# A change to a kernel

A Trainium2 kernel in raw Bass. Each change is traced through the code before it is run; then its result is given, and at the end why.

## The inputs

From the reference program:

~~~python
D_MODEL = 1024
BATCH = 1
SEQ = 256
DEPTH = 4
CHUNK = 64
Q_BLOCK = 128
HEAD_DIM = 64
FOX_HEADS = D_MODEL // HEAD_DIM
DIFF_HEADS = D_MODEL // (2 * HEAD_DIM)
ROT_DIM = HEAD_DIM // 4
ROPE_THETA = 500000.0
CONV_WIDTH = 31
D_FF = ((8 * D_MODEL // 3 + 127) // 128) * 128
N_MIXERS = 3
N_FOX = (DEPTH + 2) // 3
N_CONV = (DEPTH + 1) // 3
N_DIFF = DEPTH // 3
EPS = 1e-6
kernel_name = 'hybrid_fox_conformer_diffattn_trunk'
~~~

The reference program's inputs, by name, type and shape:

~~~text
x: float32 [1, 256, 1024]
positions: int32 [1, 256]
norm_ffn1: float32 [4, 1024]
norm_mix: float32 [4, 1024]
norm_ffn2: float32 [4, 1024]
ffn1_w_gate: float32 [4, 1024, 2816]
ffn1_w_up: float32 [4, 1024, 2816]
ffn1_w_down: float32 [4, 2816, 1024]
ffn2_w_gate: float32 [4, 1024, 2816]
ffn2_w_up: float32 [4, 1024, 2816]
ffn2_w_down: float32 [4, 2816, 1024]
fox_w_in: float32 [2, 1024, 3088]
fox_b_f: float32 [2, 16]
fox_q_gain: float32 [2, 64]
fox_k_gain: float32 [2, 64]
fox_w_out: float32 [2, 1024, 1024]
conv_w_pw1: float32 [1, 1024, 2048]
conv_b_pw1: float32 [1, 2048]
conv_w_dw: float32 [1, 31, 1024]
conv_b_dw: float32 [1, 1024]
conv_ln_g: float32 [1, 1024]
conv_ln_b: float32 [1, 1024]
conv_w_pw2: float32 [1, 1024, 1024]
conv_b_pw2: float32 [1, 1024]
diff_w_in: float32 [1, 1024, 3072]
diff_q_gain: float32 [1, 64]
diff_k_gain: float32 [1, 64]
diff_lambda_q1: float32 [1, 64]
diff_lambda_k1: float32 [1, 64]
diff_lambda_q2: float32 [1, 64]
diff_lambda_k2: float32 [1, 64]
diff_sub_gain: float32 [1, 128]
diff_w_out: float32 [1, 1024, 1024]
~~~

## The kernel

This version passes the check below. Parts that the changes do not touch are left out, as marked.

~~~python
import math
from contextlib import ExitStack
import concourse.bass as bass
from concourse import mybir
# ... lines 5 to 10 stand in the diff
P = 128
DEPTH = 4
SEQ = 256
D = 1024
KT = D // P
D_FF = ((8 * D // 3 + 127) // 128) * 128
PAIRS = D_FF // 256
HEAD = 64
FOX_HEADS = D // HEAD
GROUPS = D // 256
TAPS = 31
# ... lines 22 to 27 stand in the diff
TWO_PI_1, TWO_PI_2 = 6.28125, 1.9350051879882812e-3
TWO_PI_3 = 2.0 * math.pi - TWO_PI_1 - TWO_PI_2
MIXERS = ["fox", "conv", "diff"]
PHASES = [k for i in range(DEPTH) for k in ("ffn", MIXERS[i % 3], "ffn")]
BLOCKS = {"ffn": 3 * PAIRS, "fox": 4 * GROUPS, "conv": 3 * GROUPS, "diff": 4 * GROUPS}
NORM_COL = 0
PW1_COL = NORM_COL + 3 * DEPTH * KT
DW_B_COL = PW1_COL + 16
LN_G_COL = DW_B_COL + KT
LN_B_COL = LN_G_COL + KT
PW2_COL = LN_B_COL + KT
HEAD_COL = PW2_COL + KT
DW_COL = HEAD_COL + 7
VEC_COLS = DW_COL + TAPS * KT
def build_trunk(nc, A, out):
    phases = PHASES
# ... lines 44 to 50 left out
    with ExitStack() as ctx:
        def sb(name, shape, dt=F32):
            return ctx.enter_context(nc.sbuf_tensor("sb_" + name, shape, dt))
# ... lines 54 to 57 left out
        w_low = [sb(f"w_low{i}", [P, 2048], F32R) for i in range(RING)]
        xT = sb("xT", [P, KT, SEQ])
# ... lines 60 to 65 stand in the diff
        gate_silu = sb("gate_silu", [P, 512])
        gate_scaled = sb("gate_scaled", [P, 512])
        hidden = sb("hidden", [P, 512])
        h_high = [sb(f"h_high{i}", [P, 512], F32R) for i in range(2)]
        h_low = [sb(f"h_low{i}", [P, 512], F32R) for i in range(2)]
        q_raw, k_raw = sb("q_raw", [P, 512]), gate_scaled
        q_square, k_square = sb("q_square", [P, 512]), sb("k_square", [P, 512])
# ... lines 73 to 81 left out
        o_high = sb("o_high", [P, KT, SEQ], F32R)
        o_low = sb("o_low", [P, KT, SEQ], F32R)
        gate_w = sb("gate_w", [P, KT, FOX_HEADS])
        gate_w_high = sb("gate_w_high", [P, KT, FOX_HEADS], F32R)
        gate_w_low = sb("gate_w_low", [P, KT, FOX_HEADS], F32R)
        logit = sb("logit", [P, 2, FOX_HEADS])
        logit_abs = sb("logit_abs", [P, 2, FOX_HEADS])
# ... lines 89 to 97 stand in the diff
        ln_work = u_pad[:, :, TAPS - 1:]
        ln_inv = q_raw[:, 0:SEQ]
        ident = sb("ident", [P, P])
        ones = sb("ones", [P, P])
        ones_heads = sb("ones_heads", [P, P])
        upper = sb("upper", [P, P])
        causal = sb("causal", [P, 384])
# ... lines 105 to 119 stand in the diff
        fox_bias = sb("fox_bias", [P, 2 * FOX_HEADS])
        lam_rows = sb("lam_rows", [1, 4, HEAD])
# ... lines 122 to 126 left out
        bank = [ctx.enter_context(nc.psum_tensor(f"bank{i}", [P, 512], F32)) for i in range(8)]
        names = (
# ... lines 129 to 132 left out
            "x_turned vec_turned vec_copied small_done rope_step act_rope_step lam_step "
# ... lines 134 to 137 left out
            "o_copied o_sq_ready o_sum_done o_log_ready o_inv_ready o_normed lam_scaled "
            "gate_w_loaded gate_w_high_ready gate_w_low_ready logits_done logit_ready logit_parts log_f_ready "
# ... lines 140 to 146 stand in the diff
        def raw_uses(b, u=0, per=0):
            return 16 * (b // RING + 1) + u * (16 * per // RING)
        def pair(t):
            return t.rearrange("p (a n) -> p a n", a=2)
        def over_tokens(row, n=2):
            return row.unsqueeze(1).broadcast_to([P, n, SEQ])
# ... lines 153 to 159 stand in the diff
        block = ctx.enter_context(nc.Block())
        @block.sync
        def _(sp):
            def load(b, src, u=0, per=0):
                if b >= RING or not isinstance(u, int):
                    sp.wait_ge(S["low_ready"], b - RING + 1 + u * per)
                dst = raw[b % RING][:, :].rearrange("p (k n) -> p k n", k=src.shape[1])
                sp.dma_start(dst, src).then_inc(raw_landed[b % RING], 16)
            def columns(w, at):
                return w[:, bass.ds(at, 256)].rearrange("(k p) n -> p k n", p=P)
            def rows(w, at):
                return w[bass.ds(at, 256), :].rearrange("(f p) n -> p f n", p=P)
            for tt in range(2):
                sp.dma_start(by_token[tt], A["x"][0, tt * P:(tt + 1) * P, :]).then_inc(S["x_loaded"], 16)
            for i, kind in enumerate(phases):
                b, n, layer = starts[i], number(i), layer_of(i)
                if kind == "ffn":
                    which = "ffn1" if i % 3 == 0 else "ffn2"
                    wg, wu, wd = (A[f"{which}_w_{m}"][layer] for m in ("gate", "up", "down"))
                    def two_pairs(u):
                        for q in range(2):
                            at = u * 512 + (q + 1) * 256
# ... lines 182 to 212 left out
            for tt in range(2):
                sp.wait_ge(S["final_copied"], 2 * (tt + 1))
                sp.dma_start(out[0, tt * P:(tt + 1) * P, :], by_token[tt]).then_inc(S["out_stored"], 16)
            sp.wait_ge(S["out_stored"], 32)
        @block.gpsimd
        def _(pool):
# ... lines 219 to 221 left out
            pool.memset(ones[:, :], 1.0).then_inc(S["pool_consts"], 1)
            pool.memset(u_pad[:, :, 0:TAPS - 1], 0.0).then_inc(S["pool_consts"], 1)
# ... lines 224 to 228 left out
            done = 9
            for at in (0, 256):
# ... lines 231 to 233 left out
                pool.wait_ge(S["pool_consts"], done + 1)
                pool.memset(chunked[0:HEAD, at + HEAD:at + P], MASKED).then_inc(S["pool_consts"], 1)
                pool.wait_ge(S["pool_consts"], done + 2)
                done += 2
            for m in range(2):
# ... lines 239 to 256 stand in the diff
                return v.rearrange("a (t p) -> (a t) p", p=P)
            for kind, name in enumerate(("norm_ffn1", "norm_mix", "norm_ffn2")):
                act.dma_start(vec_rows[32 * kind:32 * kind + 32, 0, :], rows_of(A[name])).then_inc(S["vec_loaded"], 16)
            at = 0
            for name in ("conv_b_pw1", "conv_b_dw", "conv_ln_g", "conv_ln_b", "conv_b_pw2"):
                n = 16 if name == "conv_b_pw1" else 8
                act.dma_start(vec_rows[at:at + n, 1, :], rows_of(A[name])).then_inc(S["vec_loaded"], 16)
                at += n
            taps = rows_of(A["conv_w_dw"][0])
# ... lines 266 to 274 left out
            act.dma_start(head_rows[6:7, :], A["diff_sub_gain"]).then_inc(S["vec_loaded"], 16)
# ... lines 276 to 280 left out
            def split_high(b, u=0, per=0):
                if b >= n_blocks:
                    return
                act.wait_ge(raw_landed[b % RING], raw_uses(b, u, per))
                if b >= RING:
                    act.wait_ge(S["block_done"], b - RING + 1 + u * per)
                act.activation(w_high[b % RING][:, :], raw[b % RING][:, :], ACT.Copy).then_inc(S["high_ready"], 1)
            def boundary(i):
                col = NORM_COL + (i % 3) * DEPTH * KT + layer_of(i) * KT
                if i == 0:
                    act.wait_ge(S["vec_copied"], 5)
# ... lines 292 to 305 left out
            def ffn(i):
# ... lines 307 to 310 left out
                def high(p, u=0):
# ... lines 312 to 330 left out
            def attention(i):
# ... lines 332 to 341 left out
                def square(x, g, u):
                    src, dst = {"q": (q_raw, q_square), "k": (k_raw, k_square)}[x]
# ... lines 344 to 397 left out
                if fox:
                    act.wait_ge(S["gate_w_loaded"], 16 * (w + 1))
                    act.activation(gate_w_high[:, :, :], gate_w[:, :, :], ACT.Copy).then_inc(S["gate_w_high_ready"], 1)
# ... lines 401 to 403 left out
                    act.activation(logit_abs[:, :, :], logit_abs[:, :, :], ACT.Exp, scale=-1.0
                                   ).then_inc(S["logit_parts"], 1)
                    act.wait_ge(S["logit_parts"], 3 * w + 2)
                    act.activation(logit_abs[:, :, :], logit_abs[:, :, :], ACT.Ln, bias=ones[:, 0:1]
                                   ).then_inc(S["logit_parts"], 1)
# ... lines 409 to 415 stand in the diff
                g = GROUPS - 1
                e = b + 3 * GROUPS
                exps(0, g, 0)
                exps(1, g, 0)
                split_high(e + 2)
# ... lines 421 to 433 left out
            def conv(i):
                b = starts[i]
                for j in range(GROUPS):
                    split_high(b + 2 * j + 2)
                    split_high(b + 2 * j + 3)
                    act.wait_ge(S["conv_g_ready"], j + 1)
                    for m in range(2):
# ... lines 441 to 446 stand in the diff
                                   ).then_inc(S["centred_sq"], 1)
                act.wait_ge(S["var_done"], 1)
                act.activation(root[:, 0:SEQ], bank[5][:, 0:SEQ], ACT.Sqrt, scale=1.0 / D, bias=eps[:, :]
                               ).then_inc(S["ln_root_ready"], 1)
                e = b + 2 * GROUPS
                for T in range(4):
                    act.wait_ge(S["ln_scaled"], T + 1)
                    for t in (2 * T, 2 * T + 1):
                        act.activation(ln_work[:, t, :], y_conv[:, t, :], ACT.Silu,
                                       scale=vec[:, LN_G_COL + t:LN_G_COL + t + 1],
                                       bias=vec[:, LN_B_COL + t:LN_B_COL + t + 1]).then_inc(S["ln_silu"], 1)
# ... lines 458 to 464 stand in the diff
            split_high(0)
            act.wait_ge(S["lam_step"], 2)
# ... lines 467 to 477 left out
        def _(dve):
            def split_low(b, u=0, per=0):
                if b >= n_blocks:
                    return
                dve.wait_ge(S["high_ready"], b + 1 + u * per)
                dve.tensor_tensor(w_low[b % RING][:, :], raw[b % RING][:, :], w_high[b % RING][:, :].bitcast(F32),
                                  ALU.subtract).then_inc(S["low_ready"], 1)
            def wait_out_bank(i, T):
                if T < 3:
                    dve.wait_ge(S["out_bank_done"], 3 * (i - 1) + T + 1)
                else:
                    dve.wait_ge(S["block_done"], starts[i])
            def update_x(i, T):
                if i == 0:
                    dve.wait_ge(S["x_turned"], T + 1)
# ... lines 493 to 495 left out
                if phases[i - 1] == "conv":
                    for m in range(2):
                        t = 2 * T + m
                        ins = dve.scalar_tensor_tensor(xT[:, t, :], bank[T][:, m * SEQ:(m + 1) * SEQ],
# ... lines 500 to 506 left out
            def boundary(i):
                col = NORM_COL + (i % 3) * DEPTH * KT + layer_of(i) * KT
                def low(T):
# ... lines 510 to 562 left out
            def attention(i):
# ... lines 564 to 621 left out
                def combine(h, g, u):
# ... lines 623 to 631 left out
                    for qb, cols in enumerate((slice(0, P), slice(P, 384))):
                        dve.wait_ge(S["probs_half"], 2 * c + qb + 1)
                        ins = dve.scalar_tensor_tensor(scores[0][:, cols], scores[1][:, cols],
# ... lines 635 to 637 left out
                def values(j, u):
# ... lines 639 to 642 left out
                    for tt in range(2):
                        ins = dve.tensor_scalar(v_nat[:, tt, :], bank[2][:, tt * 256:(tt + 1) * 256],
                                                inv_rms[:, SEQ + tt:SEQ + tt + 1], None, ALU.mult)
                    ins.then_inc(S["v_ready"], 1)
                def o_part(g, u):
                    at = bass.ds(2 * (g + u), 2)
# ... lines 649 to 692 left out
                if fox:
                    dve.wait_ge(S["gate_w_high_ready"], w + 1)
                    dve.tensor_tensor(gate_w_low[:, :, :], gate_w[:, :, :], gate_w_high[:, :, :].bitcast(F32),
                                      ALU.subtract).then_inc(S["gate_w_low_ready"], 1)
                    dve.wait_ge(S["logits_done"], w + 1)
                    for tt in range(2):
                        dve.scalar_tensor_tensor(logit[:, tt, :], bank[6][:, 16 * tt:16 * tt + 16],
                                                 inv_rms[:, SEQ + tt:SEQ + tt + 1],
                                                 fox_bias[:, w * FOX_HEADS:(w + 1) * FOX_HEADS],
                                                 ALU.mult, ALU.add).then_inc(S["logit_ready"], 1)
                    dve.wait_ge(S["logit_ready"], 2 * w + 2)
                    dve.tensor_scalar(logit_neg[:, :, :], logit[:, :, :], 0.0, None, ALU.min
                                      ).then_inc(S["logit_neg_ready"], 1)
                    dve.wait_ge(S["logit_neg_ready"], w + 1)
# ... lines 707 to 717 stand in the diff
                mask_and_max(0, g, 0)
                mask_and_max(1, g, 0)
# ... lines 720 to 732 left out
                split_low(e + 3)
                split_low(e + 4)
# ... lines 735 to 745 stand in the diff
                                      over_tokens(inv_rms[:, 0:SEQ]), ALU.mult).then_inc(S["conv_g_ready"], 1)
                    dve.wait_ge(S["conv_a_ready"], j + 1)
                    dve.wait_ge(S["sigmoid_ready"], 2 * j + 2)
                    for m in range(2):
                        t = 2 * j + m
                        dve.scalar_tensor_tensor(u_pad[:, t, TAPS - 1:], gate_in[:, m * SEQ:(m + 1) * SEQ],
                                                 vec[:, PW1_COL + t:PW1_COL + t + 1],
# ... lines 753 to 775 stand in the diff
                dve.reciprocal(ln_inv[:, :], root[:, 0:SEQ]).then_inc(S["ln_inv_ready"], 1)
                dve.wait_ge(S["ln_inv_ready"], 1)
                for T in range(4):
                    dve.tensor_tensor(y_conv[:, 2 * T:2 * T + 2, :], y_conv[:, 2 * T:2 * T + 2, :],
                                      over_tokens(ln_inv[:, :]), ALU.mult).then_inc(S["ln_scaled"], 1)
                for T in range(4):
                    dve.wait_ge(S["o_high_ready"], o_before[i] + T + 1)
# ... lines 783 to 790 stand in the diff
            dve.memset(rope_rows[:, :, :], 0.0).then_inc(S["dve_consts"], 1)
            dve.wait_ge(S["dve_consts"], 3)
            half = ROT // 2
            per_head = rope_rows[:, :, :].rearrange("o r (h a c) -> o r h a c", h=2, c=half)
            for c in range(half):
                dve.memset(per_head[:, 0, :, 0:2, c], ROPE_THETA ** (-2.0 * c / ROT)).then_inc(S["dve_consts"], 1)
            dve.memset(per_head[:, 1, :, 0, :], -1.0).then_inc(S["dve_consts"], 1)
# ... lines 798 to 809 stand in the diff
                              ).then_inc(S["lam_step"], 1)
            dve.wait_ge(S["lam_step"], 1)
            dve.tensor_reduce(lam_sums[:, :], lam_products[:, :, :], AX.X, ALU.add).then_inc(S["lam_step"], 1)
            dve.wait_ge(S["vec_turned"], 1)
            for n, (col, width) in enumerate(((NORM_COL, 96), (PW1_COL, 48), (DW_COL, 124), (DW_COL + 124, 124),
                                              (HEAD_COL, 7))):
                at = [0, 96, 144, 268, 392][n]
                dve.tensor_copy(vec[:, col:col + width], bank[6][:, at:at + width]).then_inc(S["vec_copied"], 1)
            dve.wait_ge(S["vec_copied"], 5)
            for col, n, s in ((HEAD_COL, 2, fox_scale), (HEAD_COL + 4, 1, fox_scale), (HEAD_COL + 6, 1, 1.0 - lambda_init)):
                dve.tensor_scalar(vec[:, col:col + n], vec[:, col:col + n], s, None, ALU.mult
                                  ).then_inc(S["vec_copied"], 1)
# ... lines 822 to 838 left out
            dve.tensor_scalar(turns[:, :], turns[:, :], ROUND, None, ALU.subtract).then_inc(S["rope_step"], 1)
# ... lines 840 to 847 left out
            dve.tensor_scalar(sinT[:, :], sinT[:, :], rope_cols[:, 1:2], None, ALU.mult).then_inc(S["rope_step"], 1)
# ... lines 849 to 856 left out
            dve.wait_ge(S["vec_copied"], 8)
            for i, kind in enumerate(phases):
                boundary(i)
                {"ffn": ffn, "fox": attention, "diff": attention, "conv": conv}[kind](i)
# ... lines 861 to 867 stand in the diff
                    dve.wait_ge(S["final_turned"], n + 1)
                    dve.tensor_copy(by_token[tt][:, m * 512:(m + 1) * 512], bank[4 + n][:, :]
                                    ).then_inc(S["final_copied"], 1)
        @block.tensor
        def _(pe):
            def three_passes(dst, s_high, s_low, m_high, m_low, first, last, loose=False):
# ... lines 874 to 878 left out
            def columns_half(dst, b, n, fresh=None):
                high, low = (t[b % RING][:, :].rearrange("p (k n) -> p k n", k=KT) for t in (w_high, w_low))
                for k in range(KT):
                    if fresh is not None:
                        pe.wait_ge(S["xlow_ready"], 8 * fresh + k + 1)
                    cols = slice(n * P, (n + 1) * P)
                    ins = three_passes(dst[:, n * SEQ:(n + 1) * SEQ], high[:, k, cols], low[:, k, cols],
                                       x_high[:, k, :], x_low[:, k, :], k == 0, k == KT - 1)
                return ins
            def tokens_half(dst, b, tt):
                high, low = (t[b % RING][:, :].rearrange("p (k n) -> p k n", k=KT) for t in (w_high, w_low))
                toks = slice(tt * P, (tt + 1) * P)
                for k in range(KT):
                    ins = three_passes(dst[:, tt * 256:(tt + 1) * 256], x_high[:, k, toks], x_low[:, k, toks],
                                       high[:, k, :], low[:, k, :], k == 0, k == KT - 1)
                return ins
            def rows_block(b, m_high, m_low, first, last, u=0, per=0):
                wait_block(b, u, per)
                high, low = (t[b % RING][:, :].rearrange("p (f n) -> p f n", f=2) for t in (w_high, w_low))
                for d in range(KT):
                    for f in range(2):
                        cols = slice(d * P, (d + 1) * P)
                        ins = three_passes(bank[d // 2][:, (d % 2) * SEQ:(d % 2 + 1) * SEQ],
                                           high[:, f, cols], low[:, f, cols], m_high[:, f, :], m_low[:, f, :],
                                           first and d % 2 == 0 and f == 0, last and f == 1, True)
                    if last and d % 2 and d < KT - 1:
                        ins.then_inc(S["out_bank_done"], 1)
                ins.then_inc(S["block_done"], 1)
            def first_block(i, dst):
# ... lines 908 to 921 stand in the diff
                b, f = starts[i], number(i)
                def gate_up(which, p, u=0):
# ... lines 924 to 927 left out
                    columns_half(bank[4 + which], blk, 1).then_inc(S["block_done"], 1)
# ... lines 929 to 938 left out
                columns_half(bank[5], b + 1, 1).then_inc(S["block_done"], 1)
# ... lines 940 to 945 left out
            def attention(i):
# ... lines 947 to 949 left out
                def head_scores(m, g, u):
                    c = 16 * a + 4 * g + m + 4 * u
                    dst = bank[4 + m % 2]
                    if m == 0:
                        pe.wait_ge(S["q_ready"], 4 * a + g + u + 1)
                        pe.wait_ge(S["k_ready"], 4 * a + g + u + 1)
                        if fox:
                            pe.wait_ge(S["neg_cum_ready"], w + 1)
# ... lines 958 to 961 left out
                    tile, r = m // 2, slice(HEAD * (m % 2), HEAD * (m % 2) + HEAD)
                    for qb, cols, keys in ((0, slice(0, P), P), (1, slice(P, 384), SEQ)):
                        q = qT[r, tile * SEQ + qb * P:tile * SEQ + (qb + 1) * P]
# ... lines 965 to 971 stand in the diff
                    pe.wait_ge(S["probs_ready"], c + 1)
                    if m == 1 and not fox:
                        pe.wait_ge(S["probsT_ready"], c)
                    dst = bank[([6, 5, 6, 4] if fox else [6, 6])[m]]
                    for n in range(3):
                        ins = pe.transpose(dst[:, n * P:(n + 1) * P], scores[m % 2 if fox else 0][:, n * P:(n + 1) * P],
                                           ident[:, :])
                    ins.then_inc(S["probs_turned"], 1)
                def values(m, g, u):
# ... lines 981 to 986 left out
                    if fox:
                        r, at = slice(HEAD * (m % 2), HEAD * (m % 2) + HEAD), (m // 2) * SEQ
                        cols = slice(HEAD * m, HEAD * m + HEAD)
                    else:
                        r, at, cols = slice(0, P), m * SEQ, slice(P * m, P * m + P)
# ... lines 992 to 1011 left out
                def group(j, u=0):
# ... lines 1013 to 1046 left out
                    tokens_half(bank[2], v_blk, 1).then_inc(S["block_done"], 1)
# ... lines 1048 to 1062 left out
                def forget_gates():
                    pe.wait_ge(S["gate_w_low_ready"], w + 1)
                    for tt in range(2):
                        toks = slice(tt * P, (tt + 1) * P)
                        for k in range(KT):
                            ins = three_passes(bank[6][:, 16 * tt:16 * tt + 16], x_high[:, k, toks], x_low[:, k, toks],
# ... lines 1069 to 1083 stand in the diff
                    rows_block(b + 3 * GROUPS + n, o_high[:, 2 * n:2 * n + 2, :], o_low[:, 2 * n:2 * n + 2, :],
                               n == 0, n == GROUPS - 1)
                group(0)
                if fox:
                    cumulate()
                with pe.Fori(0, GROUPS - 1) as u:
# ... lines 1090 to 1093 left out
                pe.wait_ge(S["v_ready"], 4 * a + GROUPS)
# ... lines 1095 to 1116 left out
            def conv(i):
                b = starts[i]
                for j in range(2 * GROUPS):
# ... lines 1120 to 1122 left out
                    wait_block(b + j)
                    if j >= 4:
# ... lines 1125 to 1133 stand in the diff
                    ins = pe.matmul(bank[5][:, 0:SEQ], ones[:, :], ln_work[:, k, :], start=k == 0, stop=k == KT - 1)
                ins.then_inc(S["var_done"], 1)
                for n in range(GROUPS):
                    pe.wait_ge(S["o_bank_free"], o_before[i] + n + 2)
                    rows_block(b + 2 * GROUPS + n, o_high[:, 2 * n:2 * n + 2, :], o_low[:, 2 * n:2 * n + 2, :],
                               n == 0, n == GROUPS - 1)
            pe.wait_ge(S["pool_consts"], N_POOL_CONSTS)
            pe.wait_ge(S["dve_consts"], DVE_CONSTS)
            pe.wait_ge(S["vec_loaded"], 16 * 19)
            at = 0
# ... lines 1144 to 1146 left out
            pe.transpose(bank[6][:, at:at + 7], head_rows[:, :], ident[0:7, 0:7]).then_inc(S["vec_turned"], 1)
# ... lines 1148 to 1154 left out
            for T in range(4):
                for m in range(2):
                    for tt in range(2):
                        t = 2 * T + m
                        ins = pe.transpose(bank[T][:, m * SEQ + tt * P:m * SEQ + (tt + 1) * P],
                                           by_token[tt][:, t * P:(t + 1) * P], ident[:, :])
                ins.then_inc(S["x_turned"], 1)
# ... lines 1162 to 1166 left out
            pe.wait_ge(S["x_ready"], 4 * len(phases) + 4)
            for tt in range(2):
                for m in range(2):
                    for t in range(4):
                        ins = pe.transpose(bank[4 + 2 * tt + m][:, t * P:(t + 1) * P],
# ... lines 1172 to 1194 left out
~~~

## The check

Each version is built for the chip and then run in the instruction-level simulator with its race detector on. The run must end, and the outputs must be finite and agree with the reference within bounds. A version can fail by a data race, a semaphore race, a deadlock, NaN or inf, wrong values, a read of memory that it has not written, or a refusal by the build. The simulator fills memory that was never written with NaN and refuses most reads of bytes that still belong to an earlier tile.

## Change 1, to the kernel above

~~~diff
--- before.py
+++ after.py
@@ -5,6 +5,7 @@
 F32 = mybir.dt.float32
 F32R = mybir.dt.float32r
 I32 = mybir.dt.int32
+BF16 = mybir.dt.bfloat16
 ALU = mybir.AluOpType
 ACT = mybir.ActivationFunctionType
 AX = mybir.AxisListType
@@ -22,6 +23,8 @@
 ROT = HEAD // 4
 ROPE_THETA = 500000.0
 EPS = 1e-6
+PE_TILES = (5, 6, 7)
+TAP_HALVES = ((0, 16), (16, TAPS - 16))
 RING = 3
 MASKED = -1e30
 ROUND = 1.5 * 2.0 ** 23
@@ -60,6 +63,7 @@
         x_square = sb("x_square", [P, KT, SEQ])
         x_high = sb("x_high", [P, KT, SEQ], F32R)
         x_low = sb("x_low", [P, KT, SEQ], F32R)
+        square_sum = sb("square_sum", [P, 2, SEQ])
         root = sb("root", [P, SEQ + 2])
         inv_rms = sb("inv_rms", [P, SEQ + 2])
         gate_in = sb("gate_in", [P, 512])
@@ -89,9 +93,15 @@
         logit_neg = sb("logit_neg", [P, 2, FOX_HEADS])
         log_f = sb("log_f", [P, 2, FOX_HEADS])
         cum_q = sb("cum_q", [P, 2 * FOX_HEADS])
-        neg_cumT = sb("neg_cumT", [FOX_HEADS, SEQ])
-        wide = sb("wide", [P, FOX_HEADS * SEQ])
-        neg_cum_heads = wide[:, :].rearrange("p (h n) -> p h n", h=FOX_HEADS)
+        log_f_spread = sb("log_f_spread", [P, 2, P])
+        neg_cumT = q_square[:, 0:SEQ]
+        cum_part = sb("cum_part", [P, SEQ], BF16)
+        cum_parts = sb("cum_parts", [P, SEQ], BF16)
+        head_of_row = sb("head_of_row", [P, FOX_HEADS], BF16)
+        ones_bf = sb("ones_bf", [P, P], BF16)
+        wide = sb("wide", [P, 4096])
+        neg_cum_wide = wide[:, 0:FOX_HEADS * SEQ // 2].bitcast(BF16)
+        neg_cum_heads = neg_cum_wide.rearrange("p (h n) -> p h n", h=FOX_HEADS)
         by_token = [wide[:, tt * D:(tt + 1) * D] for tt in range(2)]
         u_pad = sb("u_pad", [P, KT, TAPS - 1 + SEQ])
         y_conv = x_square
@@ -105,15 +115,15 @@
         chunked = sb("chunked", [P, 384])
         swap = sb("swap", [P, P])
         vec = sb("vec", [P, VEC_COLS])
-        vec_rows = sb("vec_rows", [P, 4, P])
-        head_rows = sb("head_rows", [7, P])
+        vec_rows = hidden[:, :].rearrange("p (a n) -> p a n", a=4)
+        head_rows = q_raw[0:7, 0:P]
         eps = sb("eps", [P, 1])
         half_pi = sb("half_pi", [P, 1])
         rope_rows = sb("rope_rows", [1, 3, P])
         rope_cols = sb("rope_cols", [P, 3])
         not_rotated = sb("not_rotated", [P, 1])
         pos_int = sb("pos_int", [1, SEQ], I32)
-        pos_row = sb("pos_row", [1, SEQ])
+        pos_row = q_square[0:1, 0:SEQ]
         angle, turns = q_inv[:, 0:SEQ], k_inv[:, 0:SEQ]
         cosT, sinT = sb("cosT", [P, SEQ]), sb("sinT", [P, SEQ])
         fox_bias_row = sb("fox_bias_row", [1, 2 * FOX_HEADS])
@@ -140,7 +150,7 @@
             "logit_neg_ready cum_done cum_q_ready neg_cumT_ready neg_cum_ready "
             "conv_a_ready conv_g_ready sigmoid_ready u_ready tap_done mean_done centred centred_sq var_done "
             "ln_root_ready ln_inv_ready ln_scaled ln_silu "
-            "final_turned final_copied wide_zeroed"
+            "final_turned final_copied square_folded diagonals_ready diagonals_used tile_convolved cum_split_step cum_parts_ready"
         ).split()
         S = {n: sem(n) for n in names}
         raw_landed = [sem(f"raw_landed{i}") for i in range(RING)]
@@ -153,7 +163,8 @@
         fox_scale = HEAD ** -0.5
         lambda_init = 0.8 - 0.6 * math.exp(-0.3 * 2)
         N_POOL_CONSTS = 15
-        DVE_CONSTS = 19
+        DVE_CONSTS = 26
+        DVE_TAPS = TAPS * (KT - len(PE_TILES))
         turned_before = [sum({"fox": FOX_HEADS, "diff": FOX_HEADS // 2}.get(k, 0) for k in phases[:i])
                          for i in range(len(phases))]
         o_before = [GROUPS * sum(k != "ffn" for k in phases[:i]) for i in range(len(phases))]
@@ -239,18 +250,47 @@
                 r = slice(HEAD * m, HEAD * m + HEAD)
                 pool.memset(ones_heads[r, r], 1.0).then_inc(S["pool_consts"], 1)
                 pool.wait_ge(S["pool_consts"], done + 1 + m)
-            pool.wait_ge(S["x_turned"], 4)
-            pool.memset(wide[:, :], 0.0).then_inc(S["wide_zeroed"], 1)
-            pool.wait_ge(S["wide_zeroed"], 1)
+            def fold_squares(i):
+                c, low, high = 6 * i, square_sum[:, 0, :], square_sum[:, 1, :]
+                def add(dst, a, b):
+                    pool.tensor_tensor(dst, a, b, ALU.add).then_inc(S["square_folded"], 1)
+                pool.wait_ge(S["xsq_ready"], 4 * i + 1)
+                if i:
+                    pool.wait_ge(S["sumsq_done"], i)
+                add(low, x_square[:, 0, :], x_square[:, 1, :])
+                for T in (1, 2):
+                    pool.wait_ge(S["xsq_ready"], 4 * i + T + 1)
+                    add(high, x_square[:, 2 * T, :], x_square[:, 2 * T + 1, :])
+                    pool.wait_ge(S["square_folded"], c + 2 * T)
+                    add(low, low, high)
+                    pool.wait_ge(S["square_folded"], c + 2 * T + 1)
+                pool.wait_ge(S["xsq_ready"], 4 * i + 4)
+                add(high, x_square[:, 6, :], x_square[:, 7, :])
+            def spread_cums(w):
+                pool.wait_ge(S["cum_parts_ready"], w + 1)
+                shape = [P, FOX_HEADS, SEQ]
+                pool.tensor_tensor(neg_cum_heads, cum_parts[:, :].unsqueeze(1).broadcast_to(shape),
+                                   head_of_row[:, :].unsqueeze(2).broadcast_to(shape),
+                                   ALU.mult).then_inc(S["neg_cum_ready"], 1)
+            def diagonals(i):
+                pool.wait_ge(S["vec_copied"], 8)
+                pool.wait_ge(S["block_done"], starts[i - 1])
+                for n, t in enumerate(PE_TILES):
+                    for half, (k, taps) in enumerate(TAP_HALVES):
+                        if n:
+                            pool.wait_ge(S["diagonals_used"], 2 * n - 1 + half)
+                        col = DW_COL + k * KT + t
+                        shape = [P, taps, P]
+                        pool.tensor_tensor(wide[:, half * 2048:half * 2048 + taps * P].rearrange("p (k c) -> p k c", c=P),
+                                           ident[:, :].unsqueeze(1).broadcast_to(shape),
+                                           vec[:, col:col + (taps - 1) * KT + 1:KT].unsqueeze(2).broadcast_to(shape),
+                                           ALU.mult).then_inc(S["diagonals_ready"], 1)
             for i, kind in enumerate(phases):
+                fold_squares(i)
                 if kind == "fox":
-                    w = i // 9
-                    pool.wait_ge(S["neg_cumT_ready"], w + 1)
-                    pool.tensor_tensor(neg_cum_heads[0:FOX_HEADS, :, :],
-                                       neg_cumT[:, :].unsqueeze(1).broadcast_to([FOX_HEADS, FOX_HEADS, SEQ]),
-                                       ident[0:FOX_HEADS, 0:FOX_HEADS].unsqueeze(2)
-                                       .broadcast_to([FOX_HEADS, FOX_HEADS, SEQ]),
-                                       ALU.mult).then_inc(S["neg_cum_ready"], 1)
+                    spread_cums(i // 9)
+                if i + 1 < len(phases) and phases[i + 1] == "conv":
+                    diagonals(i + 1)
         @block.scalar
         def _(act):
             def rows_of(v):
@@ -409,7 +449,7 @@
                 group(0)
                 if fox:
                     act.wait_ge(S["cum_done"], w + 1)
-                    act.activation(neg_cumT[:, :], bank[6][0:FOX_HEADS, P:P + SEQ], ACT.Copy, scale=-1.0
+                    act.activation(neg_cumT, bank[6][:, P:P + SEQ], ACT.Copy, scale=-1.0
                                    ).then_inc(S["neg_cumT_ready"], 1)
                 with act.Fori(0, GROUPS - 1) as u:
                     group(1, u)
@@ -441,6 +481,11 @@
                         col = PW1_COL + KT + 2 * j + m
                         act.activation(gate_silu[:, m * SEQ:(m + 1) * SEQ], gate_scaled[:, m * SEQ:(m + 1) * SEQ],
                                        ACT.Sigmoid, bias=vec[:, col:col + 1]).then_inc(S["sigmoid_ready"], 1)
+                for n, t in enumerate(PE_TILES):
+                    act.wait_ge(S["diagonals_used"], 2 * n + 2)
+                    act.activation(y_conv[:, t, :], bank[4 + n][:, 0:SEQ], ACT.Identity,
+                                   bias=vec[:, DW_B_COL + t:DW_B_COL + t + 1]).then_inc(S["tile_convolved"], 1)
+                split_high(b + 2 * GROUPS + 2)
                 for T in range(4):
                     act.wait_ge(S["centred"], T + 1)
                     act.activation(ln_work[:, 2 * T:2 * T + 2, :], y_conv[:, 2 * T:2 * T + 2, :], ACT.Square
@@ -458,7 +503,7 @@
                     act.wait_ge(S["ln_silu"], 2 * T + 2)
                     act.activation(o_high[:, 2 * T:2 * T + 2, :], ln_work[:, 2 * T:2 * T + 2, :], ACT.Copy
                                    ).then_inc(S["o_high_ready"], 1)
-                for k in range(2, 5):
+                for k in range(3, 5):
                     split_high(e + k)
             act.wait_ge(S["pool_consts"], N_POOL_CONSTS)
             act.wait_ge(S["dve_consts"], DVE_CONSTS)
@@ -707,11 +752,29 @@
                     dve.wait_ge(S["logit_parts"], 3 * w + 3)
                     dve.tensor_tensor(log_f[:, :, :], logit_neg[:, :, :], logit_abs[:, :, :], ALU.subtract
                                       ).then_inc(S["log_f_ready"], 1)
+                    dve.wait_ge(S["log_f_ready"], 4 * w + 1)
+                    for c in range(3):
+                        dve.tensor_copy(log_f_spread[:, :, 32 * c:32 * c + FOX_HEADS], log_f[:, :, :]
+                                        ).then_inc(S["log_f_ready"], 1)
                 group(0)
                 if fox:
                     dve.wait_ge(S["neg_cumT_ready"], w + 1)
                     dve.tensor_copy(cum_q[:, :], bank[6][:, 64:64 + 2 * FOX_HEADS]).then_inc(S["cum_q_ready"], 1)
                     dve.wait_ge(S["cum_q_ready"], w + 1)
+                    if w:
+                        dve.wait_ge(S["neg_cum_ready"], w)
+                    for c in range(3):
+                        rows = slice(32 * c, 32 * c + 32)
+                        dve.tensor_copy(cum_part[:, :], neg_cumT).then_inc(S["cum_split_step"], 1)
+                        dve.wait_ge(S["cum_split_step"], 7 * w + 3 * c + 1)
+                        ins = dve.tensor_copy(cum_parts[rows, :], cum_part[rows, :])
+                        if c < 2:
+                            ins.then_inc(S["cum_split_step"], 1)
+                            dve.tensor_tensor(neg_cumT, neg_cumT, cum_part[:, :], ALU.subtract
+                                              ).then_inc(S["cum_split_step"], 1)
+                            dve.wait_ge(S["cum_split_step"], 7 * w + 3 * c + 3)
+                        else:
+                            ins.then_inc(S["cum_parts_ready"], 1)
                 with dve.Fori(0, GROUPS - 1) as u:
                     group(1, u)
                 g, e = GROUPS - 1, b + 3 * GROUPS
@@ -735,11 +798,32 @@
                 o_part(g, 0)
             def conv(i):
                 b = starts[i]
+                done = {}
+                count = [0]
+                def first_taps(tiles):
+                    for t in tiles:
+                        dve.tensor_scalar(y_conv[:, t, :], u_pad[:, t, 0:SEQ], vec[:, DW_COL + t:DW_COL + t + 1],
+                                          vec[:, DW_B_COL + t:DW_B_COL + t + 1], ALU.mult, ALU.add
+                                          ).then_inc(S["tap_done"], 1)
+                        count[0] += 1
+                def more_taps(tiles, k0, rounds, a_round):
+                    n = len(tiles)
+                    with dve.Fori(0, rounds) as r:
+                        for k in range(a_round):
+                            for m, t in enumerate(tiles):
+                                dve.wait_ge(S["tap_done"], count[0] + n * (k - 1) + m + 1 + r * (n * a_round))
+                                dve.scalar_tensor_tensor(
+                                    y_conv[:, t, :], u_pad[:, t, bass.ds(r * a_round + (k0 + k), SEQ)],
+                                    vec[:, bass.ds(r * (a_round * KT) + (DW_COL + (k0 + k) * KT + t), 1)],
+                                    y_conv[:, t, :], ALU.mult, ALU.add).then_inc(S["tap_done"], 1)
+                    count[0] += n * rounds * a_round
                 for j in range(GROUPS):
                     split_low(b + 2 * j + 2)
                     dve.wait_ge(S["block_done"], b + 2 * j + 1)
                     dve.tensor_tensor(pair(gate_in[:, :]), pair(bank[2 * (j % 2)][:, :]),
                                       over_tokens(inv_rms[:, 0:SEQ]), ALU.mult).then_inc(S["conv_a_ready"], 1)
+                    if j:
+                        more_taps((0, 1), 10 * j - 4, 1, 5)
                     split_low(b + 2 * j + 3)
                     dve.wait_ge(S["block_done"], b + 2 * j + 2)
                     dve.tensor_tensor(pair(gate_scaled[:, :]), pair(bank[2 * (j % 2) + 1][:, :]),
@@ -753,23 +837,18 @@
                                                  gate_silu[:, m * SEQ:(m + 1) * SEQ], ALU.add, ALU.mult
                                                  ).then_inc(S["u_ready"], 1)
                     dve.wait_ge(S["u_ready"], 2 * j + 2)
-                    for m in range(2):
-                        t = 2 * j + m
-                        dve.tensor_scalar(y_conv[:, t, :], u_pad[:, t, 0:SEQ], vec[:, DW_COL + t:DW_COL + t + 1],
-                                          vec[:, DW_B_COL + t:DW_B_COL + t + 1], ALU.mult, ALU.add
-                                          ).then_inc(S["tap_done"], 1)
-                    with dve.Fori(0, (TAPS - 1) // 5) as r:
-                        for k in range(1, 6):
-                            for m in range(2):
-                                t = 2 * j + m
-                                dve.wait_ge(S["tap_done"], 2 * TAPS * j + 2 * k - 1 + m + 10 * r)
-                                dve.scalar_tensor_tensor(y_conv[:, t, :], u_pad[:, t, bass.ds(r * 5 + k, SEQ)],
-                                                         vec[:, bass.ds(r * (5 * KT) + (DW_COL + k * KT + t), 1)],
-                                                         y_conv[:, t, :], ALU.mult, ALU.add
-                                                         ).then_inc(S["tap_done"], 1)
+                    if j == 0:
+                        first_taps((0, 1))
+                    if j < GROUPS - 1:
+                        more_taps((0, 1), 10 * j + 1, 1, 5)
+                first_taps((2, 3, 4))
+                more_taps((2, 3, 4), 1, 6, 5)
+                e = b + 2 * GROUPS
+                split_low(e + 2)
+                assert count[0] == DVE_TAPS
                 dve.wait_ge(S["mean_done"], 1)
                 for T in range(4):
-                    dve.scalar_tensor_tensor(y_conv[:, 2 * T:2 * T + 2, :], over_tokens(bank[4][:, 0:SEQ]), -1.0 / D,
+                    dve.scalar_tensor_tensor(y_conv[:, 2 * T:2 * T + 2, :], over_tokens(bank[7][:, 0:SEQ]), -1.0 / D,
                                              y_conv[:, 2 * T:2 * T + 2, :], ALU.mult, ALU.add
                                              ).then_inc(S["centred"], 1)
                 dve.wait_ge(S["ln_root_ready"], 1)
@@ -783,8 +862,7 @@
                     dve.tensor_tensor(o_low[:, 2 * T:2 * T + 2, :], ln_work[:, 2 * T:2 * T + 2, :],
                                       o_high[:, 2 * T:2 * T + 2, :].bitcast(F32), ALU.subtract
                                       ).then_inc(S["o_bank_free"], 1)
-                e = b + 2 * GROUPS
-                for k in range(2, 5):
+                for k in range(3, 5):
                     split_low(e + k)
             dve.memset(eps[:, :], EPS).then_inc(S["dve_consts"], 1)
             dve.memset(half_pi[:, :], math.pi / 2).then_inc(S["dve_consts"], 1)
@@ -798,12 +876,21 @@
             dve.memset(per_head[:, 1, :, 1, :], 1.0).then_inc(S["dve_consts"], 1)
             dve.memset(per_head[:, 2, :, 0:2, :], 1.0).then_inc(S["dve_consts"], 1)
             dve.memset(row_sum[0][:, :], 1.0).then_inc(S["o_bank_free"], 1)
+            dve.memset(log_f_spread[:, :, :], 0.0).then_inc(S["dve_consts"], 1)
+            dve.memset(cum_parts[:, :], 0.0).then_inc(S["dve_consts"], 1)
+            dve.memset(ones_bf[:, :], 1.0).then_inc(S["dve_consts"], 1)
+            dve.memset(head_of_row[:, :], 0.0).then_inc(S["dve_consts"], 1)
             dve.wait_ge(S["pool_consts"], N_POOL_CONSTS)
             for h in range(2):
                 for c in range(2):
                     dve.tensor_copy(swap[:, HEAD * h + half * c:HEAD * h + half * (c + 1)],
                                     ident[:, HEAD * h + half * (1 - c):HEAD * h + half * (2 - c)]
                                     ).then_inc(S["dve_consts"], 1)
+            dve.wait_ge(S["dve_consts"], 22)
+            for c in range(3):
+                rows = slice(32 * c, 32 * c + 32)
+                dve.tensor_copy(head_of_row[rows, :], ident[rows, 32 * c:32 * c + FOX_HEADS]
+                                ).then_inc(S["dve_consts"], 1)
             dve.wait_ge(S["const_loaded"], 96)
             dve.tensor_copy(pos_row[:, :], pos_int[:, :]).then_inc(S["dve_consts"], 1)
             dve.tensor_tensor(lam_products[:, :, :], lam_rows[:, 0:4:2, :], lam_rows[:, 1:4:2, :], ALU.mult
@@ -861,7 +948,6 @@
             last = len(phases)
             for T in range(4):
                 update_x(last, T)
-            dve.wait_ge(S["wide_zeroed"], 1)
             for tt in range(2):
                 for m in range(2):
                     n = 2 * tt + m
@@ -908,14 +994,14 @@
                 b = starts[i]
                 wait_block(b)
                 columns_half(dst, b, 0, fresh=i)
-                pe.wait_ge(S["xsq_ready"], 4 * i + 4)
-                for k in range(KT):
-                    ins = pe.matmul(bank[7][:, 0:SEQ], ones[:, :], x_square[:, k, :], start=k == 0, stop=k == KT - 1)
+                pe.wait_ge(S["square_folded"], 6 * i + 6)
+                for k in range(2):
+                    ins = pe.matmul(bank[7][:, 0:SEQ], ones[:, :], square_sum[:, k, :], start=k == 0, stop=k == 1)
                 if phases[i] in ("fox", "diff"):
                     for tt in range(2):
-                        for k in range(KT):
-                            ins = pe.matmul(bank[7][:, SEQ + tt:SEQ + tt + 1], x_square[:, k, tt * P:(tt + 1) * P],
-                                            ones[:, 0:1], start=k == 0, stop=k == KT - 1)
+                        for k in range(2):
+                            ins = pe.matmul(bank[7][:, SEQ + tt:SEQ + tt + 1], square_sum[:, k, tt * P:(tt + 1) * P],
+                                            ones[:, 0:1], start=k == 0, stop=k == 1)
                 ins.then_inc(S["sumsq_done"], 1)
                 columns_half(dst, b, 1).then_inc(S["block_done"], 1)
             def ffn(i):
@@ -965,7 +1051,8 @@
                         ins = pe.matmul(dst[:, cols], q, kT[r, tile * SEQ:tile * SEQ + keys], start=True, stop=not fox)
                         if fox:
                             at = u * (4 * SEQ) + (4 * g + m) * SEQ
-                            ins = pe.matmul(dst[:, cols], ones[:, :], wide[:, bass.ds(at, keys)], start=False, stop=True)
+                            ins = pe.matmul(dst[:, cols], ones_bf[:, :], neg_cum_wide[:, bass.ds(at, keys)],
+                                            start=False, stop=True)
                     ins.then_inc(S["scores_done"], 1)
                 def turn(m, g, u):
                     c = turned_before[i] + per * (g + u) + m
@@ -1069,15 +1156,16 @@
                                                gate_w_high[:, k, :], gate_w_low[:, k, :], k == 0, k == KT - 1)
                     ins.then_inc(S["logits_done"], 1)
                 def cumulate():
-                    pe.wait_ge(S["log_f_ready"], w + 1)
+                    pe.wait_ge(S["log_f_ready"], 4 * (w + 1))
                     H = FOX_HEADS
                     f0, f1 = log_f[:, 0, :], log_f[:, 1, :]
                     pe.matmul(bank[6][:, 64:64 + H], upper[:, :], f0, start=True, stop=True)
                     pe.matmul(bank[6][:, 64 + H:64 + 2 * H], ones[:, :], f0, start=True, stop=False)
                     pe.matmul(bank[6][:, 64 + H:64 + 2 * H], upper[:, :], f1, start=False, stop=True)
-                    pe.matmul(bank[6][0:H, P:2 * P], f0, upper[:, :], start=True, stop=True)
-                    pe.matmul(bank[6][0:H, 2 * P:3 * P], f0, ones[:, :], start=True, stop=False)
-                    pe.matmul(bank[6][0:H, 2 * P:3 * P], f1, upper[:, :], start=False, stop=True
+                    s0, s1 = log_f_spread[:, 0, :], log_f_spread[:, 1, :]
+                    pe.matmul(bank[6][:, P:2 * P], s0, upper[:, :], start=True, stop=True)
+                    pe.matmul(bank[6][:, 2 * P:3 * P], s0, ones[:, :], start=True, stop=False)
+                    pe.matmul(bank[6][:, 2 * P:3 * P], s1, upper[:, :], start=False, stop=True
                               ).then_inc(S["cum_done"], 1)
                 def o_block(n):
                     pe.wait_ge(S["o_bank_free"], o_before[i] + n + 2)
@@ -1125,9 +1213,21 @@
                         pe.wait_ge(S["conv_g_ready" if j % 2 else "conv_a_ready"], j // 2 - 1)
                     columns_half(bank[j % 4], b + j, 0)
                     columns_half(bank[j % 4], b + j, 1).then_inc(S["block_done"], 1)
-                pe.wait_ge(S["tap_done"], 2 * TAPS * GROUPS)
-                for k in range(KT):
-                    ins = pe.matmul(bank[4][:, 0:SEQ], ones[:, :], y_conv[:, k, :], start=k == 0, stop=k == KT - 1)
+                pe.wait_ge(S["u_ready"], 2 * GROUPS)
+                for n, t in enumerate(PE_TILES):
+                    for half, (k0, taps) in enumerate(TAP_HALVES):
+                        pe.wait_ge(S["diagonals_ready"], 2 * n + half + 1)
+                        for k in range(taps):
+                            at = half * 2048 + k * P
+                            ins = pe.matmul(bank[4 + n][:, 0:SEQ], wide[:, at:at + P], u_pad[:, t, k0 + k:k0 + k + SEQ],
+                                            start=k0 + k == 0, stop=k0 + k == TAPS - 1)
+                        ins.then_inc(S["diagonals_used"], 1)
+                order = PE_TILES + tuple(t for t in range(KT) if t not in PE_TILES)
+                pe.wait_ge(S["tile_convolved"], len(PE_TILES))
+                for k, t in enumerate(order):
+                    if k == len(PE_TILES):
+                        pe.wait_ge(S["tap_done"], DVE_TAPS)
+                    ins = pe.matmul(bank[7][:, 0:SEQ], ones[:, :], y_conv[:, t, :], start=k == 0, stop=k == KT - 1)
                 ins.then_inc(S["mean_done"], 1)
                 for k in range(KT):
                     pe.wait_ge(S["centred_sq"], k // 2 + 1)
~~~

### Trace

1. Hunks in order.
   - Constants: BF16, `PE_TILES = (5, 6, 7)`, `TAP_HALVES = ((0, 16), (16, 15))`.
   - New buffers `square_sum`, `log_f_spread`, `cum_part`, `cum_parts`, `head_of_row`, `ones_bf`. `neg_cumT` and `pos_row` become views of `q_square`; `vec_rows` a view of `hidden`; `head_rows` a view of `q_raw`; `neg_cum_wide` a BF16 view of `wide`.
   - Semaphores: `wide_zeroed` goes; `square_folded`, `diagonals_ready`, `diagonals_used`, `tile_convolved`, `cum_split_step`, `cum_parts_ready` come. `DVE_CONSTS` is 26.
   - Pool: the memset of `wide` goes; `fold_squares`, `spread_cums` and `diagonals` run in the phase loop.
   - ACT: `neg_cumT` over 128 partitions, copies of banks 4 to 6 into `y_conv`, one `split_high` moved.
   - DVE: log_f spread, three-way bf16 split, taps only for tiles 0 to 4, mean from bank 7, new constants, final `wide_zeroed` wait gone.
   - PE: sum of squares from `square_sum`, bf16 bias matmul, wider cumulation, diagonal convolution, mean into bank 7.

2. Space per partition. Added: 2048 + 1024 + 512 + 512 + 32 + 256 = 4384 bytes. Removed: 1024 + 2048 + 512 + 1024 = 4608 bytes. `wide` stays at 16 KiB. The total falls by 224 bytes.

3. Constants. DVE increments before the new wait are eps, half_pi and rope_rows (3), eight frequency memsets (11), three sign and one memsets (14), four new memsets (18), four swap copies (22). `dve.wait_ge(S["dve_consts"], 22)` matches. Three `head_of_row` copies and `pos_row` bring 26. The copies start at partitions 0, 32 and 64, and row 32c+h gets its one in column h. This closes.

4. Does the setup aliasing collide? `hidden` and `q_raw` hold the row data until PE transposes it; DVE waits `vec_turned` before it reaches the phases. `pos_row` in `q_square` is first overwritten in phase 1, after the rope chain, part of which is left out. No collision is printed.

5. Fox cumulation. `log_f_ready` rises by 1 + 3 = 4 per fox phase, matching DVE's 4w+1 and PE's 4(w+1). The memset fills the unused columns of `log_f_spread`, so all 128 output rows are written. For w = 0 the split counts are: copy 1, wait 1, part copy 2, subtract 3, wait 3; 4, wait 4, 5, 6, wait 6; 7, wait 7, then `cum_parts_ready`. Seven per fox phase agrees with `7 * w`.

6. Could ACT overwrite `neg_cumT` in `q_square` while DVE reads it? ACT's group 1 squares need DVE's group 1 values of `q_raw`, and DVE enters its loop only after waiting for step 7w+7, which covers the last read of `neg_cumT`. In the other direction, ACT writes it after `cum_done`, which follows group 0 on PE; the Trainium skill states that matmuls start and complete in program order. The detailed square lines are left out; the printed ordering closes it.

7. Bias operands. Pool multiplies two bf16 SBUF inputs into bf16 SBUF, which is a legal memory choice: no PSUM is touched. The bf16 matmul accumulates into the fp32 bank that the q·k matmul opened. The view has 2048·2 = 4096 elements, enough for 16 heads of 256.

8. `fold_squares`, phase 0 with c = 0: low (1), high (2), wait 2, low (3), wait 3, high (4), wait 4, low (5), wait 5, high (6). PE waits for 6i+6 = 6. Phase 1 first waits `sumsq_done` 1, so PE has read the buffer. The counts themselves are sound.

9. Pool's order across phases. PHASES is ffn, fox, ffn, ffn, conv, ffn, ffn, diff, ffn, ffn, fox, ffn; conv is i = 4. At i = 1 Pool runs `fold_squares(1)`, then `spread_cums(0)`, which needs only work that phase 1 does after its own fold. That closes. At i = 3 Pool runs `fold_squares(3)`, bringing `square_folded` to 24, and then `if i + 1 < len(phases) and phases[i + 1] == "conv":` calls `diagonals(4)`, before `fold_squares(4)`.

10. Can `diagonals(4)` finish there? `block_done >= starts[3]` is met, since phase 2 ends. For n = 0 both halves are written and `diagonals_ready` becomes 2. For n = 1, half 0, Pool meets `pool.wait_ge(S["diagonals_used"], 2 * n - 1 + half)`, that is a wait for 1. The only increment is PE's `ins.then_inc(S["diagonals_used"], 1)` in `conv`, after `pe.wait_ge(S["u_ready"], 2 * GROUPS)`, a wait for 8.

11. What does `u_ready` need? DVE builds `u_pad` from gates multiplied by `inv_rms[:, 0:SEQ]` in phase 4. The printed place that sums the squares and increments `sumsq_done` is `first_block`, and for i = 4 it stops at `pe.wait_ge(S["square_folded"], 6 * i + 6)`, a wait for 30. Pool holds the count at 24 and is parked in `diagonals(4)`. The cycle is: Pool waits for PE's first diagonal matmuls, PE waits for Pool's fold of phase 4.

12. The call of `first_block` inside conv would lie in left-out lines 1120 to 1122. Does the cycle depend on it? If conv does call it, step 11 applies. If it does not, only phases 0 to 3 increment `sumsq_done`, giving 4; `fold_squares(5)` then waits for 5, which needs `first_block(5)`, which waits for `square_folded` 36 from that same fold. Either way the engines wait for ever.

13. Remaining places. The two wait distances after n = 0 (1, 2, 3, 4) are right for reuse of the two halves of `wide`. DVE tap counts are 2 for the first taps, 2·5 in each of seven calls (three with j below 3 on each side of a group, plus one): the calls are j = 0, 1, 2 after the gates and j = 1, 2, 3 before them, six calls, so 2 + 60 + 3 + 90 = 155 = 31·5. That corrects "seven" to six and meets the assertion on `DVE_TAPS`.

14. Forecast. Nothing printed fails in phases 0 to 3. At the entry to conv the wait for `diagonals_used` sits ahead of the fold that PE needs first, on one in-order Pool stream, on every schedule. A hang is the expected first failure; the check calls that deadlock.

Verdict before the run: it deadlocks (chance of passing: 4 in 100).

### Result

The version deadlocked.

~~~text
DeadlockException: Deadlock detected!
simulate(): machine quiescent with 45 timeline(s) still parked — deadlock:
  core 0 I-1549: parked on SemWait { wait: SyncWait { sync_type: semaphore, id: 108, ant_name: Some("sumsq_done"), wait_mode: sem_ge_imm, wait_value: Some(5), wait_reg: None }, receive_overhead_ns: 4 }
  core 0 I-3197: parked on SemWait { wait: SyncWait { sync_type: semaphore, id: 115, ant_name: Some("root_ready"), wait_mode: sem_ge_imm, wait_value: Some(5), wait_reg: None }, receive_overhead_ns: 7 }
  core 0 I-323: parked on SemWait { wait: SyncWait { sync_type: semaphore, id: 110, ant_name: Some("low_ready"), wait_mode: sem_ge_imm, wait_value: Some(118), wait_reg: None }, receive_overhead_ns: 0 }
  core 0 I-8066: parked on SemWait { wait: SyncWait { sync_type: semaphore, id: 199, ant_name: Some("square_folded"), wait_mode: sem_ge_imm, wait_value: Some(30), wait_reg: None }, receive_overhead_ns: 29 }
[cut]
~~~

## Trying a fix

Steps 9 to 11 found this fault: `square_folded` 30 is PE's wait for the fold of phase 4, and `sumsq_done` 5 follows it; the printed message is cut. Pool must fold before any wait on `diagonals_used`; splitting `diagonals` keeps its first tile built ahead.

~~~diff
--- before.py
+++ after.py
@@ -273,8 +273,8 @@
                                    head_of_row[:, :].unsqueeze(2).broadcast_to(shape),
                                    ALU.mult).then_inc(S["neg_cum_ready"], 1)
-            def diagonals(i):
+            def diagonals(i, places):
                 pool.wait_ge(S["vec_copied"], 8)
                 pool.wait_ge(S["block_done"], starts[i - 1])
-                for n, t in enumerate(PE_TILES):
+                for n, t in places:
                     for half, (k, taps) in enumerate(TAP_HALVES):
                         if n:
@@ -290,6 +290,8 @@
                 if kind == "fox":
                     spread_cums(i // 9)
+                if kind == "conv":
+                    diagonals(i, tuple(enumerate(PE_TILES))[1:])
                 if i + 1 < len(phases) and phases[i + 1] == "conv":
-                    diagonals(i + 1)
+                    diagonals(i + 1, tuple(enumerate(PE_TILES))[:1])
         @block.scalar
         def _(act):
~~~

Tile 5 is built in phase 3 without a wait on `diagonals_used`, so `fold_squares(4)` can bring `square_folded` to 30. Tiles 6 and 7 follow with waits 1 to 4, which PE's first four increments meet in order. `diagonals_ready` still ends at 6, and no space is added. The remaining risk is a fault in the convolution, the moved splits or the second fox phase, none of which the deadlocked run reached; the printed counts there agree. Chance of passing: 85 in 100.

The patched version passed the check.

The run confirms that the hang is gone and that the convolution and the second fox phase pass this check; the patched version was not run on a chip. The patch cures the fault. It gives up no overlap, since tiles 6 and 7 already had to wait for PE's work inside `conv`. The waits that `diagonals` repeats in phase 4 are already met. This check asks for no other mending.

## Why change 1 failed

Each engine takes its own stream in order, so a wait on Pool also holds back all Pool work behind it, and waits that form a cycle never end. The order is read from the code; the Trainium skill's page on debugging hangs names unsatisfiable semaphore waits as a cause of hangs, so a chip would hang too (not run).

Before the change PE summed `x_square` itself after `xsq_ready`, so no sum of squares waited for a Pool step of its own phase.

The trace in hindsight. The trace's forecast was right. Step 10 decided it, with step 11 closing the cycle. One slip stands in step 13: "2·5 in each of seven calls". The code gives six such calls for tiles 0 and 1, j = 1 to 3 before the gates and j = 0 to 2 after them; the step itself corrects this. Step 12 rested on left-out lines; the parked wait settles it, since conv does reach the wait in `first_block`. Steps 4 and 6 leaned on left-out rope and square lines; the pass of the patched version shows only that this check reports nothing there.

To carry over. When work for a later phase is hoisted ahead on one in-order engine, check each wait inside it against what that engine itself must still do before the waited signal can arrive.
